# A change to a kernel

A Trainium2 kernel in Tile for eight cores. Each change is traced through the code before it is run; then its result is given, and at the end why.

## The inputs

From the reference program:

~~~python
D_MODEL = 1024
BATCH = 1
SEQ = 2048
DEPTH = 1
CHUNK = 64
CONV_A_GROUPS = 8
CONV_A_GROUP_DIM = D_MODEL // 16
CONV_A_DIM = CONV_A_GROUPS * CONV_A_GROUP_DIM
CONV_A_WIDTH = 3
DN_HEADS = 4
DN_HEAD_DIM = D_MODEL // 8
DN_DIM = DN_HEADS * DN_HEAD_DIM
DN_CONV_WIDTH = 4
MIX_DIM = CONV_A_DIM + DN_DIM
IN_PROJ_DIM = 3 * CONV_A_DIM + 4 * DN_DIM + 2 * DN_HEADS
N_GROUPS = 4
EXPERTS_PER_GROUP = 8
N_EXPERTS = N_GROUPS * EXPERTS_PER_GROUP
TOP_K = 2
EXPERT_FF = D_MODEL // 2
MOE_BLOCK = 128
EPS = 1e-6
kernel_name = "hybrid_conv_deltanet_hmoe_block"
_drawn_inputs = setup_float32
def setup_float32(seed: int = 0) -> dict:
    key = jax.random.key(0)
    ks = jax.random.split(key, 18)
    f32 = jnp.float32
    def normal(k, shape, scale):
        return jax.random.normal(k, shape, f32) * scale
    def gain(k, shape):
        return 1.0 + 0.05 * jax.random.normal(k, shape, f32)
    dt = jnp.exp(jax.random.uniform(ks[7], (DEPTH, DN_HEADS), f32, math.log(1e-3), math.log(1e-1)))
    return {
        "x": normal(ks[0], (BATCH, SEQ, D_MODEL), 1.0),
        "mix_norm_g": gain(ks[1], (DEPTH, D_MODEL)),
        "w_in": normal(ks[2], (DEPTH, D_MODEL, IN_PROJ_DIM), D_MODEL ** -0.5),
        "conv_a_w": normal(ks[3], (DEPTH, CONV_A_WIDTH, CONV_A_DIM), CONV_A_WIDTH ** -0.5),
        "conv_a_norm_g": gain(ks[4], (DEPTH, CONV_A_DIM)),
        "dn_conv_w": normal(ks[5], (DEPTH, DN_CONV_WIDTH, 3 * DN_DIM), DN_CONV_WIDTH ** -0.5),
        "dn_a_log": jnp.log(jax.random.uniform(ks[6], (DEPTH, DN_HEADS), f32, 1.0, 16.0)),
        "dn_dt_bias": dt + jnp.log(-jnp.expm1(-dt)),
        "dn_norm_g": gain(ks[8], (DEPTH, DN_HEAD_DIM)),
        "w_out": normal(ks[9], (DEPTH, MIX_DIM, D_MODEL), MIX_DIM ** -0.5),
        "ffn_norm_g": gain(ks[10], (DEPTH, D_MODEL)),
        "router_group_w": normal(ks[11], (DEPTH, D_MODEL, N_GROUPS), D_MODEL ** -0.5),
        "router_expert_w": normal(ks[12], (DEPTH, D_MODEL, N_EXPERTS), D_MODEL ** -0.5),
        "w_gate": normal(ks[13], (DEPTH, N_EXPERTS, D_MODEL, EXPERT_FF), D_MODEL ** -0.5),
        "w_up": normal(ks[14], (DEPTH, N_EXPERTS, D_MODEL, EXPERT_FF), D_MODEL ** -0.5),
        "w_down": normal(ks[15], (DEPTH, N_EXPERTS, EXPERT_FF, D_MODEL), EXPERT_FF ** -0.5),
        "final_norm_g": gain(ks[16], (D_MODEL,)),
    }
def setup_float32(seed=0):
    import zlib
    import numpy as np
    out = dict(_drawn_inputs(seed))
    spreads = {}
    factors = {}
    for name, (base, spread) in spreads.items():
        noise = np.random.default_rng([zlib.crc32(name.encode()), seed]).standard_normal(out[name].shape)
        drawn = base * np.exp(spread * noise) if base else spread * noise
        out[name] = __import__('jax').numpy.asarray(drawn.astype(out[name].dtype))
    for name, factor in factors.items():
        out[name] = (out[name] * factor).astype(out[name].dtype)
    return out
def setup_inputs():
    return {k: jnp.asarray(v).astype(jnp.bfloat16) for k, v in setup_float32(0).items()}
~~~

## The kernel

This version passes the check below. Parts that the changes do not touch are left out, as marked.

~~~python
import ml_dtypes
import numpy as np
import concourse.bass as bass
from concourse import mybir
from concourse.libnrt import ArmIdentity
from concourse.replica_groups import get_dma_mask_from_physical
from concourse.kernels.custom_comms.mesh import tile_mesh_allgather_device, tile_mesh_einops_device
F32 = mybir.dt.float32
BF = mybir.dt.bfloat16
I32 = mybir.dt.int32
U32 = mybir.dt.uint32
AF = mybir.ActivationFunctionType
OP = mybir.AluOpType
AX = mybir.AxisListType
GROUPS = [list(range(8))]
BIG = 1.0e30
EPS = 1e-6
def input_shard_spec():
    e = ("core_a", "core_b", "hbm")
    return {
        "w_gate": (None, e, None, None),
        "w_up": (None, e, None, None),
        "w_down": (None, e, None, None),
    }
ARMS = 128
PLACE = {ArmIdentity(k, n=ARMS).logical: ArmIdentity(k, n=ARMS).pa for k in range(ARMS)}
def _route(src, dst):
    return get_dma_mask_from_physical(PLACE[src].phys % ARMS, PLACE[dst].phys % ARMS)
# ... lines 29 to 52 left out
def kernel(tc, ins, outs):
    nc = tc.nc
    out = outs[0]
    V, S, T, G = nc.vector, nc.scalar, nc.tensor, nc.gpsimd
# ... lines 57 to 69 left out
    hall = [nc.dram_tensor(f"hall{w}", [1024, 1024], BF) for w in range(2)]
    part = [nc.dram_tensor(f"part{w}", [1024 + 128, 1024], BF) for w in range(2)]
    pid = nc.sync.partition_id()
    vpid = nc.vector.partition_id()
    def row128(ap):
        return ap.rearrange("(n p) -> n p", p=128)
    with (
        tc.sbuf_pool(name="keep", bufs=1) as keep,
        tc.psum_pool(name="ps", bufs=8) as psp,
    ):
        def ps(shape, dt=F32):
            return psp.tile(shape, dt, name="bank", tag="bank")
        onesb = keep.tile([128, 128], BF, name="onesb")
        V.memset(onesb[:], 1.0)
        identt = keep.tile([128, 131], BF, name="identt")
        G.dma_start(out=identt[:], in_=d_identb[:, :])
        identb = identt[:, 0:128]
        vecA = keep.tile([56, 128], BF, name="vecA")
# ... lines 88 to 90 left out
        xs = keep.tile([128, 2, 1024], BF, name="xs")
# ... lines 92 to 94 left out
        xh = keep.tile([3, 1024], BF, name="xh")
        nc.sync.dma_start(out=xh[:], in_=x[bass.ds((pid * 256 + 2045) % 2048, 3), :])
        core = keep.tile([128, 2], F32, name="core")
        nc.sync.dma_start(out=core[:], in_=d_core[bass.ds(pid, 1), :].to_broadcast([128, 2]))
        vecB = keep.tile([17, 128], BF, name="vecB")
# ... lines 100 to 102 left out
        eps_t = keep.tile([128, 4], F32, name="eps_t")
# ... lines 104 to 106 left out
        ones32 = keep.tile([128, 128], F32, name="ones32")
        V.memset(ones32[:], 1.0)
        sel = keep.tile([128, sel_np.shape[1]], F32, name="sel")
        ident = sel[:, 0:128]
        ucum = sel[:, 128:256]
        selb = keep.tile([128, selb_np.shape[1]], BF, name="selb")
# ... lines 113 to 117 left out
        small = keep.tile([128, small_np.shape[1]], F32, name="small")
        w_out = keep.tile([128, 8, 1024], BF, name="w_out", tag="wout")
        wr_b = keep.tile([128, 8, 36], BF, name="wr_b")
        gf8 = keep.tile([8, 128], BF, name="gf8")
        gfb = keep.tile([128, 1024], BF, name="gfb")
        gfin = keep.tile([128, 1024], BF, name="gfin")
        wmoe = {}
        def silu2(out, e, src):
            S.activation(e, src, AF.Tanh, scale=0.5)
            V.scalar_tensor_tensor(out, e, 1.0, src, OP.add, OP.mult)
        def behind(i, after, reason):
            if after is not None:
                tc.add_manual_dep(i.ins, after.ins.name, mybir.DependencyInfo(mybir.DependencyClass.Sync, mybir.DependencyReason.DATA), reason=reason)
        def load_moe(names, into=None, eng=nc.sync, after=None, **kw):
            for j, nm in enumerate(names):
                kind, m = nm[:2], int(nm[2])
                src = {"wg": "w_gate", "wu": "w_up", "wd": "w_down"}[kind]
                kt = 4 if kind == "wd" else 8
                if into is None:
                    wmoe[nm] = keep.tile([128, kt, 4096 // kt], BF, name=nm, **kw)[:]
                else:
                    wmoe[nm] = into[:, j * 4096:j * 4096 + 4096].rearrange("p (k f) -> p k f", k=kt)
                i = eng.dma_start(out=wmoe[nm], in_=ins[src][0, m].rearrange("(k p) f -> p k f", p=128))
                behind(i, after, "rows of the first wave go first")
        with tc.sbuf_pool(name="p1", bufs=1) as p1, tc.sbuf_pool(name="wk", bufs=2) as wk, tc.manual_schedule(engines={nc.scalar.engine, nc.tensor.engine, nc.sync.engine}):
            xq = p1.tile([96, 32], BF, name="xq")
            nc.sync.dma_start(out=xq[:], in_=x[bass.ds((pid * 256 + 2045) % 2048, 3), :].rearrange("r (p f) -> (r p) f", f=32))
            wba = p1.tile([128, 8, 8], BF, name="wba")
            nc.sync.dma_start(out=wba[:], in_=w_in[:, 3584:3592].rearrange("(k p) n -> p k n", p=128))
            adt = p1.tile([128, 2, 4], BF, name="adt")
# ... lines 148 to 151 left out
            zt = p1.tile([128, 1024], BF, name="zt")
            G.memset(zt[:], 0.0)
            wt = {}
            def load_w(g):
                wt[g] = keep.tile([128, 8, 512], BF, name="win", tag="win", bufs=3)
                nc.sync.dma_start(out=wt[g][:], in_=w_in[:, g * 512:(g + 1) * 512].rearrange("(k p) n -> p k n", p=128))
# ... lines 158 to 162 left out
            st = p1.tile([128, 4], F32, name="st")
            V.memset(st[:], 1.0)
            warm2 = ps([128, 512])
            junk = wk.tile([128, 1024], BF, name="junk", tag="rs")
            vT_ps = ps([128, 56], BF)
            T.transpose(vT_ps[:], vecA[:], identb[0:56, 0:56])
            vT = keep.tile([128, 56], F32, name="vT")
# ... lines 170 to 172 left out
            diagq = keep.tile([128, 4, 4, 128], BF, name="diagq", tag="x2")
            diagk = keep.tile([128, 4, 8, 128], BF, name="diagk", tag="t16")
            def diag(j, n):
                return diagq[:, j, n, :] if n < 4 else diagk[:, j, n - 4, :]
            def mk_diag(n, eng):
                for j in range(4):
                    eng.tensor_scalar(diag(j, n), identb, vT[:, 8 + j * 12 + n:9 + j * 12 + n], None, OP.mult)
            for n in (4, 5, 6, 7, 0, 1):
                mk_diag(n, G)
            hn = keep.tile([128, 2, 1024], BF, name="hn", tag="t8", bufs=1)
            hT = p1.tile([128, 8, 260], BF, name="hT")
            rh = p1.tile([128, 4], F32, name="rh")
            hmask = p1.tile([96, 3], F32, name="hmask")
# ... lines 186 to 190 left out
            jh = wk.tile([128, 1024], BF, name="jh", tag="oo")
            V.scalar_tensor_tensor(jh[:], xs[:, 1, :], 1.0, xs[:, 1, :], OP.mult, OP.mult, accum_out=st[:, 1:2])
            jq = p1.tile([96, 32], F32, name="jq")
# ... lines 194 to 213 left out
            hx = p1.tile([128, 8, 4], F32, name="hx")
            V.tensor_tensor(hx[:, :, 0:3], tph[:, :, 0:3], vT[:, 0:8].unsqueeze(2).to_broadcast([128, 8, 3]), OP.mult)
            V.scalar_tensor_tensor(hT[:, :, 0:3], hx[:, :, 0:3], core[:, 0:1], rh[:, 0:3].unsqueeze(1).to_broadcast([128, 8, 3]), OP.mult, OP.mult)
            def proj(g, m):
                pp = ps([128, 260])
                for k in range(8):
                    T.matmul(pp[:, 0:259], lhsT=wt[g][:, k, m * 128:(m + 1) * 128], rhs=hT[:, k, 0:259], start=(k == 0), stop=(k == 7))
                return pp
            qkv = p1.tile([128, 12, 256], BF, name="qkv")
            pjs = {}
            sqs = {}
            def conv_p(n):
                pjs[n] = proj(3 + n // 4, n % 4)
            def conv_cp(n):
                pp = pjs[n]
                pjs[n] = wk.tile([128, 260], BF, name="pj", bufs=4)
                S.copy(pjs[n][:, 0:259], pp[:, 0:259])
            def conv_a(n):
                conv_p(n)
                conv_cp(n)
            def conv_b(n):
                cp = ps([128, 256])
                for j in range(4):
                    T.matmul(cp[:], lhsT=diag(j, n), rhs=pjs[n][:, j:j + 256], start=(j == 0), stop=(j == 3))
                th = wk.tile([128, 260], F32, name="th", tag="th")[:, 0:256]
                silu2(qkv[:, n, :], th, cp[:])
                if n < 8:
                    sqs[n] = wk.tile([128, 256], BF, name="sq", bufs=4)
                    V.tensor_tensor(sqs[n][:], qkv[:, n, :], qkv[:, n, :], OP.mult)
            ssp = {}
            def conv_c(n):
                if n % 4 == 0:
                    ssp[n // 4] = ps([128, 2, 4])
                for t in range(2):
                    T.matmul(ssp[n // 4][:, t, n % 4:n % 4 + 1], lhsT=sqs[n][:, t * 128:(t + 1) * 128], rhs=onesb[:, 0:1], start=True, stop=True)
            sm = p1.tile([128, 24, 8], F32, name="sm")
            def col(i):
                return sm[:, i, :]
            def col3(i):
                return sm[:, i, :].rearrange("p (t h) -> p t h", t=2)
# ... lines 254 to 258 left out
            ea = p1.tile([128, 4], F32, name="ea")
# ... lines 260 to 292 left out
            conv_p(9)
            def zero_part(w):
                nc.sync.dma_start(out=part[w][0:1024, :].rearrange("(t p) d -> p t d", p=128), in_=zt[:].unsqueeze(1).to_broadcast([128, 8, 1024]))
            zero_part(0)
# ... lines 297 to 299 left out
            def split3(c):
                r3 = p1.tile([128, 3, 8], BF, name=f"r3_{c}")
                V.tensor_copy(r3[:, 0, :], col(c))
                V.tensor_tensor(col(tmp), col(c), r3[:, 0, :], OP.subtract)
                V.tensor_copy(r3[:, 1, :], col(tmp))
                V.tensor_tensor(r3[:, 2, :], col(tmp), r3[:, 1, :], OP.subtract)
                return r3
# ... lines 307 to 311 left out
            pxa = keep.tile([128, 4096], BF, name="pxa", tag="pxa")
            pxb = keep.tile([128, 4096], BF, name="pxb", tag="pxb")
            def sub(tl, lo, n):
                return tl[:, lo:lo + 8 * n].rearrange("p (u f) -> p u f", u=8)
            DT = sub(pxa, 3072, 128)
            D = sub(pxb, 0, 128)
# ... lines 318 to 320 left out
            kd = keep.tile([128, 8, 128], BF, name="kd", tag="t8", bufs=1)
            def bc(c, t):
                return sm[:, c, t * 4:t * 4 + 4].unsqueeze(2).to_broadcast([128, 4, 128])
            Ln_ = sub(pxa, 2048, 128)
            AT = p1.tile([128, 8, 128], BF, name="AT")
            qd = p1.tile([128, 8, 128], BF, name="qd")
            ee = p1.tile([128, 2, 4, 128], F32, name="ee", tag="t4")
# ... lines 328 to 354 left out
            def prep_k():
                S.activation(col(tmp2), col(tmp2), AF.Exp)
                V.tensor_tensor(col(skb), col(tmp2), col(beta), OP.mult)
                V.tensor_tensor(col(tmp), col(skd), col(R1c), OP.subtract)
                S.activation(col(egl), col(skd), AF.Exp)
                S.activation(col(skd), col(tmp), AF.Exp)
            def prep_kt(t):
                us = slice(t * 4, t * 4 + 4)
                kps = ps([128, 4, 128], BF)
                for h in range(4):
                    T.transpose(kps[:, h, :], qkv[:, 4 + h, t * 128:(t + 1) * 128], identb)
                V.tensor_tensor(vbk[:, us, 128:256], kps[:], bc(skb, t), OP.mult)
                V.tensor_tensor(kd[:, us, :], kps[:], bc(skd, t), OP.mult)
            def prep_v(t):
                us = slice(t * 4, t * 4 + 4)
                kps = ps([128, 4, 128], BF)
                for h in range(4):
                    T.transpose(kps[:, h, :], qkv[:, 8 + h, t * 128:(t + 1) * 128], identb)
                V.tensor_tensor(vbk[:, us, 0:128], kps[:], bc(hb, t), OP.mult)
            r2s = {}
            def prep_r_p(t):
                r2s[t] = ps([128, 4, 128])
                for h in range(4):
                    u = t * 4 + h
                    for j in range(3):
                        T.matmul(r2s[t][:, h, :], lhsT=R2s[0][:, j, u:u + 1].to_broadcast([128, 128]), rhs=identb, start=(j == 0), stop=(j == 2))
            def prep_r(t):
# ... lines 382 to 386 left out
                e2, e3 = ee[:, t], wk.tile([128, 4, 128], F32, name="e3", tag="oo")[:]
# ... lines 388 to 395 left out
            def prep_q(t):
                us = slice(t * 4, t * 4 + 4)
                tsl = slice(t * 128, (t + 1) * 128)
                qk = ps([128, 4, 128])
                for h in range(4):
                    T.matmul(qk[:, h, :], lhsT=qkv[:, 4 + h, tsl], rhs=qkv[:, h, tsl], start=True, stop=True)
                V.tensor_tensor(AT[:, us, :], qk[:], ee[:, t], OP.mult)
            z2 = p1.tile([128, 4, 256], BF, name="z2")
            def z_tile(m, pp=None):
                pp = pp or proj(6, m)
                th = wk.tile([128, 260], F32, name="th", tag="th")[:, 0:256]
                silu2(z2[:, m, :], th, pp[:, 3:259])
            fill = [lambda: z_tile(0), lambda: conv_b(8), lambda: conv_b(9), lambda: prep_kt(0), lambda: conv_b(10), lambda: prep_kt(1), lambda: conv_b(11),
                    lambda: prep_v(0), lambda: z_tile(1), lambda: prep_v(1), lambda: z_tile(2), lambda: z_tile(3)]
            def filler():
                if fill:
                    fill.pop(0)()
            prep_k()
            conv_cp(10)
            conv_cp(11)
            def halves(ap, s, odd):
                return ap.rearrange("p u (b o s) -> p u b o s", o=2, s=s)[:, :, :, 1 if odd else 0, :]
            for l in range(7):
                s = 1 << l
                if l:
                    Q = sub(pxb, 1024 + l % 3 * 1024, 128)
                    G.tensor_copy(Q, identb.unsqueeze(1).to_broadcast([128, 8, 128]))
                else:
                    Q = DT
                mask = halves(selb[:, 256 + l * 128:384 + l * 128].unsqueeze(1).to_broadcast([128, 4, 128]), s, True)
                iod = halves(identb.unsqueeze(1), s, True)[:, 0]
                for t in range(2):
                    us = slice(t * 4, t * 4 + 4)
                    pq = ps([128, 4, 64 // s, s])
                    for h in range(4):
                        u = t * 4 + h
                        T.matmul(pq[:, h], lhsT=Ln_[:, u, :], rhs=halves(DT[:, u:u + 1, :], s, True)[:, 0] if l else iod, start=True, stop=l > 0)
                        if not l:
                            T.matmul(pq[:, h], lhsT=identb, rhs=iod, start=False, stop=True)
                    V.tensor_tensor(halves(Q[:, us, :], s, True), pq[:], mask, OP.mult)
# ... lines 436 to 440 left out
                for t in range(2):
# ... lines 442 to 448 left out
                    if l < 6:
                        p3 = ps([128, 4, 64 // s, s])
                        for h in range(4):
                            u = t * 4 + h
                            T.matmul(p3[:, h], lhsT=Q[:, u, :], rhs=halves(D[:, u:u + 1, :], s, False)[:, 0], start=True, stop=True)
                        (S.copy if l else V.tensor_copy)(halves(D[:, us, :], s, False), p3[:])
                filler()
            while fill:
                filler()
            load_w(2)
            uw = p1.tile([128, 8, 256], BF, name="uw", tag="t4b")
            for u2 in (0, 2, 1, 3):
                pu = ps([128, 2, 256])
                for i in range(2):
                    u = u2 * 2 + i
                    T.matmul(pu[:, i, :], lhsT=DT[:, u, :], rhs=vbk[:, u, :], start=True, stop=True)
                S.copy(uw[:, u2 * 2:u2 * 2 + 2, :], pu[:])
            M0 = p1.tile([128, 4, 128], BF, name="M0")
            N0 = p1.tile([128, 4, 128], BF, name="N0")
            M1T = p1.tile([128, 4, 128], BF, name="M1T", tag="M1T")
# ... lines 469 to 481 left out
            mn = p1.tile([128, 4, 256], BF, name="mn", tag="yT")
            for h in range(4):
# ... lines 484 to 486 left out
                T.matmul(pm[:, 128:256], lhsT=kd[:, 4 + h, :], rhs=uw[:, 4 + h, 0:128], start=False, stop=True)
                (S.copy if h % 2 == 0 else V.tensor_copy)(mn[:, h, :], pm[:])
            mnall = keep.tile([128, 8, 1024], BF, name="mnall", tag="t16")
            tile_mesh_allgather_device(tc, mnall[:], mn[:].rearrange("p h f -> p (h f)"), "R p f -> S p R f", replica_groups=GROUPS)
            mnv = mnall[:].rearrange("p r (h f) -> p r h f", h=4)
            Sall = keep.tile([128, 8, 512], BF, name="Sall", tag="t8", bufs=1)
            V.memset(Sall[:, 0, :], 0.0)
            def s_step(r):
                psd = ps([128, 2, 128])
                psa = ps([128, 2, 128])
                for h in range(2, 4):
                    T.matmul(psa[:, h - 2, :], lhsT=identb, rhs=mnv[:, r, h, 128:256], start=True, stop=False)
                    T.matmul(psa[:, h - 2, :], lhsT=mnv[:, r, h, 0:128], rhs=Sall[:, r, h * 128:(h + 1) * 128], start=False, stop=True)
                for h in range(2):
                    T.matmul(psd[:, h, :], lhsT=mnv[:, r, h, 0:128], rhs=Sall[:, r, h * 128:(h + 1) * 128], start=True, stop=True)
                S.copy(Sall[:, r + 1, 256:512].rearrange("p (h f) -> p h f", h=2), psa[:])
                V.tensor_tensor(Sall[:, r + 1, 0:256].rearrange("p (h f) -> p h f", h=2), psd[:], mnv[:, r, 0:2, 128:256], OP.add)
# ... lines 504 to 515 left out
            vB = keep.tile([128, 17], F32, name="vB")
            V.tensor_copy(vB[:], vB_ps[:])
            yc = [p1.tile([128, 4, 128], F32, name=f"yc{t}") for t in range(2)]
            phs = {}
            def a_hc_p(m2, t, g):
                pp = ps([128, 2, 131])
                for i in range(2):
                    m = m2 * 2 + i
                    for k in range(8):
                        T.matmul(pp[:, i, :], lhsT=wt[g][:, k, m * 128:(m + 1) * 128], rhs=hT[:, k, t * 128:t * 128 + 131], start=(k == 0), stop=(k == 7))
                phs[m2, t, g] = pp
            def a_hc_v(m2, t):
                ac = wk.tile([128, 2, 131], F32, name="ac", tag="th")
                S.copy(ac[:], phs[m2, t, 2][:])
                ch = wk.tile([128, 2, 131], F32, name="ch", tag="th")
                pin(t, V.tensor_tensor(ch[:], phs[m2, t, 0][:], ac[:], OP.mult))
                for i in range(2):
                    m = m2 * 2 + i
                    if t:
                        S.activation(yc[t][:, m, :], ch[:, i, 1:129], AF.Copy, scale=vB[:, m:m + 1])
                    else:
                        V.tensor_scalar(yc[t][:, m, :], ch[:, i, 1:129], vB[:, m:m + 1], None, OP.mult)
                    for j in range(1, 3):
                        V.scalar_tensor_tensor(yc[t][:, m, :], ch[:, i, 1 + j:129 + j], vB[:, 4 * j + m:4 * j + m + 1], yc[t][:, m, :], OP.mult, OP.add)
            def a_hc(m2, t):
                a_hc_p(m2, t, 0)
                a_hc_p(m2, t, 2)
                a_hc_v(m2, t)
            def pin(t, ins):
                if t:
                    tc.keep_in_program_order(ins)
            pbs = {}
            def a_b_p(t):
                pbs[t] = ps([128, 4, 128])
                for m in range(4):
                    for k in range(8):
                        T.matmul(pbs[t][:, m, :], lhsT=wt[1][:, k, m * 128:(m + 1) * 128], rhs=hT[:, k, 3 + t * 128:131 + t * 128], start=(k == 0), stop=(k == 7))
            def a_b_v(t):
                V.tensor_tensor(yc[t][:], yc[t][:], pbs[t][:], OP.mult)
            def a_b(t):
                a_b_p(t)
                a_b_v(t)
            def rstd_bc(src, n, lhs):
                sq = wk.tile([128, 4, 128], BF, name="sqn")
                S.activation(sq[:], src, AF.Square)
                pv = ps([128, 4, 128])
                T.matmul(pv[:], lhsT=lhs, rhs=sq[:], start=True, stop=True)
                def rest():
                    rs = wk.tile([128, 4, 128], F32, name="rs", tag="rs")
                    S.activation(rs[:], pv[:], AF.Ln, scale=1.0 / n, bias=eps_t[:, 0:1])
                    S.activation(rs[:], rs[:], AF.Exp, scale=-0.5)
                    return rs
                return rest
            def a_norm(t):
                rs = rstd_bc(yc[t][:], 64.0, blkb)()
                for m in range(4):
                    V.scalar_tensor_tensor(yT[:, m, t * 128:t * 128 + 128], yc[t][:, m, :], vB[:, 12 + m:13 + m], rs[:, m, :], OP.mult, OP.mult)
            yT = p1.tile([128, 8, 256], BF, name="yT", tag="yT")
            def lnq_cols():
                S.activation(col3(lnq), ssp[0][:], AF.Ln, bias=eps_t[:, 1:2])
                V.scalar_tensor_tensor(col(R2c), col(lnq), -0.5, col(Gc), OP.mult, OP.add)
                V.tensor_scalar(col(R2c), col(R2c), float(np.log(128.0 ** -0.5)), None, OP.add)
                return split3(R2c)
            BT = p1.tile([128, 2, 4, 128], BF, name="BT")
            Sin = p1.tile([128, 4, 128], BF, name="Sin")
            b1 = p1.tile([128, 4, 128], BF, name="b1", tag="M1T")
            hg = p1.tile([128, 1], F32, name="hg")
            V.tensor_scalar(hg[:], vB[:, 16:17], 0.5, None, OP.mult)
            def map_q(t):
                pb = ps([128, 4, 128])
                for h in range(4):
                    T.matmul(pb[:, h, :], lhsT=uw[:, t * 4 + h, 128:256], rhs=AT[:, t * 4 + h, :], start=True, stop=True)
                V.tensor_tensor(b1[:] if t else BT[:, 0], qd[:, t * 4:t * 4 + 4, :], pb[:], OP.subtract)
            def map_q2():
                pc = ps([128, 4, 128])
                for h in range(4):
                    T.matmul(pc[:, h, :], lhsT=M0[:, h, :], rhs=b1[:, h, :], start=True, stop=True)
                S.copy(BT[:, 1], pc[:])
            pos = {}
            def heads(t):
                pos[t] = ps([128, 4, 128])
                for h in range(4):
                    T.matmul(pos[t][:, h, :], lhsT=uw[:, t * 4 + h, 0:128], rhs=AT[:, t * 4 + h, :], start=True, stop=False)
                    if t:
                        T.matmul(pos[t][:, h, :], lhsT=N0[:, h, :], rhs=b1[:, h, :], start=False, stop=False)
                    T.matmul(pos[t][:, h, :], lhsT=Sin[:, h, :], rhs=BT[:, t, h, :], start=False, stop=True)
            def heads_out(t, rs):
                oo = wk.tile([128, 4, 128], F32, name="oo", tag="oo")
                V.scalar_tensor_tensor(oo[:], pos[t][:], hg[:, 0:1], rs[:], OP.mult, OP.mult)
                V.tensor_tensor(yT[:, 4:8, t * 128:t * 128 + 128], oo[:], z2[:, :, t * 128:t * 128 + 128], OP.mult)
            x2 = keep.tile([128, 2, 1024], F32, name="x2", tag="x2")
            xo = {}
            def out_proj(t, nh, ks):
                fresh = (t, nh) not in xo
                if fresh:
                    xo[t, nh] = ps([128, 512])
                for k in ks:
                    T.matmul(xo[t, nh][:], lhsT=yT[:, k, t * 128:(t + 1) * 128], rhs=w_out[:, k, nh * 512:(nh + 1) * 512], start=(fresh and k == ks[0]), stop=(not fresh and k == ks[-1]))
                if not fresh:
                    V.tensor_tensor(x2[:, t, nh * 512:(nh + 1) * 512], xo[t, nh][:], xs[:, t, nh * 512:(nh + 1) * 512], OP.add)
            st2 = keep.tile([128, 2], F32, name="st2")
            gfT = keep.tile([128, 8], F32, name="gfT")
            wr = keep.tile([128, 8, 36], F32, name="wr")
            lg = keep.tile([128, 2, 40], F32, name="lg")
            metaA = [keep.tile([128, 8, 4], F32, name=f"metaA{w}") for w in range(2)]
            def route_w():
                gps2 = ps([128, 128], BF)
                T.transpose(gps2[:, 0:8], gf8[:], identb[0:8, 0:8])
                V.tensor_copy(gfT[:], gps2[:, 0:8])
                V.tensor_tensor(wr[:], wr_b[:], gfT[:].unsqueeze(2).to_broadcast([128, 8, 36]), OP.mult)
                V.memset(lg[:], -BIG)
            def route(t, xT, junk2, pool):
                for kh in range(2):
                    tp = ps([128, 4, 128])
                    for k in range(4):
                        T.transpose(tp[:, k, :], x2[:, t, (kh * 4 + k) * 128:(kh * 4 + k + 1) * 128], ident)
                    if kh == 0:
                        V.tensor_copy(xT[:, kh * 4:kh * 4 + 4, :], tp[:])
                    else:
                        S.copy(xT[:, kh * 4:kh * 4 + 4, :], tp[:])
                S.activation(junk2, x2[:, t, :], AF.Square, accum_out=st2[:, t:t + 1])
                S.activation(st2[:, t:t + 1], st2[:, t:t + 1], AF.Ln, scale=1.0 / 1024, bias=eps_t[:, 0:1])
                S.activation(st2[:, t:t + 1], st2[:, t:t + 1], AF.Exp, scale=-0.5)
                yield
                pl = ps([128, 36])
                for k in range(8):
                    T.matmul(pl[:], lhsT=xT[:, k, :], rhs=wr[:, k, :], start=(k == 0), stop=(k == 7))
                V.tensor_scalar(lg[:, t, 0:4], pl[:, 0:4], st2[:, t:t + 1], None, OP.mult)
                V.tensor_scalar(lg[:, t, 8:40], pl[:, 4:36], st2[:, t:t + 1], None, OP.mult)
                meta = pool.tile([128, 4], F32, name="meta", bufs=1)
                m8 = pool.tile([128, 8], F32, name="m8", bufs=1)
                i8 = pool.tile([128, 8], U32, name="i8", bufs=1)
                sc = pool.tile([128, 8], F32, name="sc", bufs=1)
                V.max(m8[:], lg[:, t, 0:8])
                V.max_index(i8[:], m8[:], lg[:, t, 0:8])
                V.tensor_copy(sc[:, 0:1], i8[:, 0:1])
                V.tensor_scalar(sc[:, 1:2], m8[:, 0:1], -1.0, None, OP.mult)
                eg = pool.tile([128, 4], F32, name="eg", bufs=1)
                S.activation(eg[:], lg[:, t, 0:4], AF.Exp, bias=sc[:, 1:2], accum_out=sc[:, 2:3])
                ml = pool.tile([128, 32], F32, name="ml", bufs=1)
                V.tensor_scalar(ml[:], small[:, 48:80], sc[:, 0:1], -BIG, OP.not_equal, OP.mult)
                V.tensor_tensor(ml[:], ml[:], lg[:, t, 8:40], OP.add)
                v8 = pool.tile([128, 8], F32, name="v8", bufs=1)
                j8 = pool.tile([128, 8], U32, name="j8", bufs=1)
                V.max(v8[:], ml[:])
                V.max_index(j8[:], v8[:], ml[:])
                V.tensor_tensor(sc[:, 4:5], v8[:, 1:2], v8[:, 0:1], OP.subtract)
                yield
                S.activation(sc[:, 5:6], sc[:, 4:5], AF.Exp)
                V.tensor_copy(meta[:, 0:2], j8[:, 0:2])
                V.tensor_scalar(sc[:, 6:7], sc[:, 5:6], 1.0, sc[:, 2:3], OP.add, OP.mult)
                V.reciprocal(meta[:, 2:3], sc[:, 6:7])
                V.tensor_tensor(meta[:, 3:4], meta[:, 2:3], sc[:, 5:6], OP.mult)
                tile_mesh_einops_device(tc, metaA[t][:], meta[:], repeat="R p f -> S p R f", replica_groups=GROUPS, stream="meta")
                yield
            def send(t):
                h2 = xs[:, t, :]
                tc.keep_in_program_order(V.scalar_tensor_tensor(h2, x2[:, t, :], st2[:, t:t + 1], gfb[:], OP.mult, OP.mult))
                tile_mesh_einops_device(tc, hall[t][:, :].rearrange("(r p) d -> p r d", r=8), h2, repeat="R p d -> S p R d", replica_groups=GROUPS, stream="h")
            npass = keep.tile([1, 2], I32, name="npass")
            rows = keep.tile([1, 2], I32, name="rows")
            first = {}
            def slots(w, pool):
                mv = metaA[w][:].rearrange("p r f -> p f r")
                le = pool.tile([128, 2, 8], F32, name="le", bufs=1)
                first[w] = V.tensor_scalar(le[:], mv[:, 0:2, :], core[:, 1:2], None, OP.subtract)
                eq = pool.tile([128, 2, 4, 8], F32, name="eq", **({"tag": "sq", "bufs": 4} if pool is wk else {"bufs": 1}))
# ... lines 683 to 685 left out
                msk = pool.tile([128, 32], BF, name="msk", bufs=1)
# ... lines 687 to 690 left out
                tot = pool.tile([128, 2, 32], F32, name="tot", **({"tag": "sq", "bufs": 4} if pool is wk else {"bufs": 1}))
                V.tensor_copy(tot[:].rearrange("p a f -> p (a f)"), pr[:])
                inc = pool.tile([128, 32], F32, name="inc", bufs=1)
                V.tensor_tensor_scan(inc[:], small[:, 0:32], tot[:, 1, :], 0.0, OP.mult, OP.add)
                rk = pool.tile([128, 32], F32, name="rk", bufs=1)
                V.tensor_tensor(rk[:], inc[:], tot[:, 1, :], OP.subtract)
                V.tensor_tensor(rk[:], rk[:], tot[:, 0, :], OP.add)
                rsel = pool.tile([128, 2, 32], F32, name="rsel", **({"tag": "sq", "bufs": 4} if pool is wk else {"bufs": 1}))
                V.tensor_tensor(rsel[:], eqf, rk[:].unsqueeze(1).to_broadcast([128, 2, 32]), OP.mult)
                rc = keep.tile([128, 2, 8], F32, name=f"rc{w}")
                V.tensor_reduce(rc[:], rsel[:].rearrange("p c (m r) -> p c r m", m=4), AX.X, OP.add)
                ghi = pool.tile([128, 2, 8], BF, name="ghi", bufs=1)
                V.tensor_copy(ghi[:], mv[:, 2:4, :])
                glo = pool.tile([128, 2, 8], F32, name="glo", bufs=1)
                V.tensor_tensor(glo[:], mv[:, 2:4, :], ghi[:], OP.subtract)
                rv = keep.tile([128, 16, 4, 4], BF, name=f"rv{w}")
# ... lines 707 to 709 left out
                used = pool.tile([1, 4], F32, name="used", bufs=1)
                V.tensor_scalar(used[:], inc[0:1].rearrange("p (m r) -> p m r", r=8)[:, :, 7], 128.0, -1.0, OP.min, OP.add)
                V.tensor_scalar(used[:], used[:], 0.0, None, OP.max)
                usei = pool.tile([1, 4], I32, name="usei", bufs=1)
# ... lines 714 to 718 left out
                cmx = pool.tile([128, 1], F32, name="cmx", bufs=1)
                V.tensor_reduce(cmx[:], inc[:].rearrange("p (m r) -> p m r", r=8)[:, :, 7], AX.X, OP.max)
                over = pool.tile([128, 7], F32, name="over", bufs=1)
                V.tensor_scalar(over[:], small[:, 33:40], cmx[:, 0:1], None, OP.is_lt)
                ovs = pool.tile([128, 1], F32, name="ovs", bufs=1)
                V.tensor_reduce(ovs[:], over[:], AX.X, OP.add)
                V.tensor_copy(npass[:, w:w + 1], ovs[0:1, :])
                return rc, rv
            def table(rc, rv, ob, pool, sfx=""):
                for i in range(16):
# ... lines 729 to 732 left out
                sl = pool.tile([128, 4, 4], F32, name="sl" + sfx, bufs=1)
                V.tensor_copy(sl[:], pi[:])
                id1 = pool.tile([128, 4], F32, name="id1" + sfx, bufs=1)
                V.scalar_tensor_tensor(id1[:], sl[:, 0, :], -1.0, sl[:, 1, :], OP.add, OP.add)
                gidx = (pool if sfx == "x" else keep).tile([128, 4], I32, name="gidx" + sfx)
                V.tensor_scalar(gidx[:], id1[:], 0.0, None, OP.max)
                emp = pool.tile([128, 4], F32, name="emp" + sfx, bufs=1)
                V.tensor_scalar(emp[:], id1[:], 0.0, small[:, 80:81], OP.is_lt, OP.mult)
                sidx = (pool if sfx == "x" else keep).tile([128, 4], I32, name="sidx" + sfx)
                V.tensor_tensor(sidx[:], id1[:], emp[:], OP.add)
                gat = (pool if sfx == "x" else keep).tile([128, 4], F32, name="gat" + sfx)
                V.tensor_tensor(gat[:], sl[:, 2, :], sl[:, 3, :], OP.add)
                V.tensor_scalar(gat[:], gat[:], 0.5, None, OP.mult)
                return gidx, sidx, gat
            last = {}
            def gather(w, m, gidx, X):
                last[w] = G.indirect_dma_start(out=X, out_offset=None, in_=hall[w][:, :], in_offset=bass.IndirectOffsetOnAxis(ap=gidx[:, m:m + 1].bitcast(U32), axis=0))
                return X
            for i in range(6):
                if i < 4:
# ... lines 753 to 778 left out
            late = keep.tile([128, 8192], BF, name="late", tag="t16")
            load_moe(["wu2", "wd2"], into=late)
            scr = keep.tile([128, 4096], BF, name="scr", tag="pxb")
            xT0 = scr[:, 0:2048].bitcast(F32).rearrange("p (k f) -> p k f", k=8)
            ob0 = scr[:, 2048:4096].rearrange("p (i f) -> p i f", i=16)
            junk0 = wk.tile([128, 1024], BF, name="junk0", tag="rs")
            rt = route(0, xT0, junk0[:], wk)
            next(rt)
            prep_r_p(1)
            next(rt)
            next(rt)
            send(0)
            a_hc_p(1, 1, 0)
# ... lines 792 to 804 left out
            X0 = keep.tile([128, 4, 1024], BF, name="X0", tag="t8", bufs=1)
            Xs = {(0, m): gather(0, m, tab[0][0], X0[:, m, :]) for m in range(4)}
            heads_out(1, rs1)
            for nh in range(2):
# ... lines 809 to 817 left out
            zero_part(1)
        with tc.sbuf_pool(name="p2", bufs=1) as p2, tc.sbuf_pool(name="w2", bufs=2) as w2, tc.manual_schedule(engines={nc.scalar.engine, nc.tensor.engine, nc.gpsimd.engine}):
            shapes = {(w, m): T.shape_register(w * 4 + m) for w in range(2) for m in range(4)}
            zrow = p2.tile([1, 128], BF, name="zrow")
            G.memset(zrow[:], 0.0)
            def load_shapes(w):
                n = nc.values_load(rows[0:1, w:w + 1], engines=(nc.tensor.engine,), min_val=0, max_val=2 ** 31 - 1)
                T.move_shape([shapes[w, m] for m in range(4)], [[(1, ((n >> (7 * m)) & 127) + 1)] for m in range(4)])
            def gate_up(w, m, X, shape=None):
                def live(ap):
                    return ap if shape is None else ap.shape_from_register(shape)
                XT = w2.tile([128, 8, 128], BF, name="XT")
                for kh in range(2):
                    tp = ps([128, 4, 128], BF)
                    for k in range(4):
                        T.transpose(tp[:, k, :], X[:, (kh * 4 + k) * 128:(kh * 4 + k + 1) * 128], identb)
                    (V.tensor_copy if kh else S.copy)(XT[:, kh * 4:kh * 4 + 4, :], tp[:])
                pg = ps([128, 4, 128])
                pu = ps([128, 4, 128])
                if shape is not None:
                    for pp in (pg, pu):
                        T.matmul(pp[:], lhsT=zrow[:], rhs=zrow[:].unsqueeze(1).to_broadcast([1, 4, 128]), start=True, stop=True)
                for wn, pp in ((f"wg{m}", pg), (f"wu{m}", pu)):
                    for f in range(4):
                        for k in range(8):
                            T.matmul(live(pp[:, f, :]), lhsT=wmoe[wn][:, k, f * 128:(f + 1) * 128], rhs=live(XT[:, k, :]), start=(k == 0), stop=(k == 7))
                th = w2.tile([128, 4, 128], F32, name="th2")
                S.activation(th[:], pg[:], AF.Tanh, scale=0.5)
                V.scalar_tensor_tensor(th[:], th[:], 1.0, pg[:], OP.add, OP.mult)
                act = w2.tile([128, 4, 128], BF, name="act", bufs=3)
                V.tensor_tensor(act[:], th[:], pu[:], OP.mult)
                return act
            def down(w, m, act, sidx, gat):
                y = w2.tile([128, 1024], BF, name="y", bufs=4)
                for nh in range(2):
                    py = ps([128, 512])
                    for f in range(4):
                        T.matmul(py[:], lhsT=act[:, f, :], rhs=wmoe[f"wd{m}"][:, f, nh * 512:(nh + 1) * 512], start=(f == 0), stop=(f == 3))
                    if nh == 0:
                        S.activation(y[:, 0:512], py[:], AF.Copy, scale=gat[:, m:m + 1])
                    else:
                        V.tensor_scalar(y[:, 512:1024], py[:], gat[:, m:m + 1], None, OP.mult)
                G.indirect_dma_start(out=part[w][:, :], out_offset=bass.IndirectOffsetOnAxis(ap=sidx[:, m:m + 1].bitcast(U32), axis=0), in_=y[:], in_offset=None, compute_op=OP.add)
            def overflow(w, rc, rv):
                n = nc.values_load(npass[0:1, w:w + 1], min_val=0, max_val=7)
                with tc.If(n > 0):
                    with tc.For_i(0, n, 1):
                        V.tensor_scalar(rc[:], rc[:], -128.0, None, OP.add)
                        gi, si, ga = table(rc, rv, w2.tile([128, 16, 128], BF, name="ob", tag="ob"), w2, "x")
                        with tc.For_i(0, 4, 1) as m:
                            wgu = keep.tile([128, 2, 8, 512], BF, name="wgu", tag="wout")
                            buf = p2.tile([128, 8192], BF, name="buf", tag="finA")
                            wd = buf[:, 0:4096].rearrange("p (k f) -> p k f", k=4)
                            X = buf[:, 4096:5120]
                            XT = buf[:, 5120:6144].rearrange("p (k f) -> p k f", k=8)
                            act = buf[:, 6144:6656]
                            actT = buf[:, 6656:7168].rearrange("p (k f) -> p k f", k=4)
                            y = buf[:, 7168:8192]
                            for j, (dst, src) in enumerate(((wgu[:, 0], "w_gate"), (wgu[:, 1], "w_up"), (wd, "w_down"))):
                                nc.sync.dma_start(out=dst, in_=ins[src][0, bass.ds(m, 1)].rearrange("e (k p) f -> p (e k) f", p=128))
                            cix = w2.tile([128, 2], I32, name="cix")
                            cga = w2.tile([128, 1], F32, name="cga")
                            V.tensor_copy(cix[:, 0:1], gi[:, bass.ds(m, 1)])
                            V.tensor_copy(cix[:, 1:2], si[:, bass.ds(m, 1)])
                            V.tensor_copy(cga[:], ga[:, bass.ds(m, 1)])
                            G.indirect_dma_start(out=X, out_offset=None, in_=hall[w][:, :], in_offset=bass.IndirectOffsetOnAxis(ap=cix[:, 0:1].bitcast(U32), axis=0))
                            tp = ps([128, 8, 128], BF)
                            for k in range(8):
                                T.transpose(tp[:, k, :], X[:, k * 128:(k + 1) * 128], identb)
                            V.tensor_copy(XT, tp[:])
                            pp = [ps([128, 512]), ps([128, 512])]
                            for j in range(2):
                                for k in range(8):
                                    T.matmul(pp[j][:], lhsT=XT[:, k, :], rhs=wgu[:, j, k, :], start=(k == 0), stop=(k == 7))
                            th = X.bitcast(F32)
                            S.activation(th, pp[0][:], AF.Tanh, scale=0.5)
                            V.scalar_tensor_tensor(th, th, 1.0, pp[0][:], OP.add, OP.mult)
                            V.tensor_tensor(act, th, pp[1][:], OP.mult)
                            tq = ps([128, 4, 128], BF)
                            for f in range(4):
                                T.transpose(tq[:, f, :], act[:, f * 128:(f + 1) * 128], identb)
                            V.tensor_copy(actT, tq[:])
                            for nh in range(2):
                                py = ps([128, 512])
                                for f in range(4):
                                    T.matmul(py[:], lhsT=actT[:, f, :], rhs=wd[:, f, nh * 512:(nh + 1) * 512], start=(f == 0), stop=(f == 3))
                                V.tensor_scalar(y[:, nh * 512:(nh + 1) * 512], py[:], cga[:, 0:1], None, OP.mult)
                            G.indirect_dma_start(out=part[w][:, :], out_offset=bass.IndirectOffsetOnAxis(ap=cix[:, 1:2].bitcast(U32), axis=0), in_=y, in_offset=None, compute_op=OP.add)
            def warm(n):
                pw = ps([128, 512])
                for i in range(n):
                    T.matmul(pw[:], lhsT=onesb[:], rhs=onesb[:].unsqueeze(1).to_broadcast([128, 4, 128]), start=True, stop=True)
            rcvs = {}
            def combine(w):
                rcvs[w] = keep.tile([128, 2, 8, 512], BF, name="rcv", tag=("wout", "t16")[w])
                rcv = rcvs[w]
                with tc.collective(replica_groups=GROUPS, shared_outs=[rcv[:, nh] for nh in range(2)], sems=2, stream=f"a2a{w}") as cc:
                    incs = [cc.remote_dma_broadcast_einops(rcv[:, nh], part[w][0:1024, nh * 512:(nh + 1) * 512], remote_sem=cc.sems[nh], rearrange="R (S p) d -> S p R d", sizes={"p": 128}) for nh in range(2)]
                    for nh in range(2):
                        cc.wait_inc(cc.sems[nh], incs[nh], acquire=[rcv[:, nh]])
            st3 = p2.tile([128, 4], F32, name="st3")
            def final(t):
                rcv = rcvs[t]
                tc.keep_in_program_order(S.preload_act_table_set("natural_log_exp_and_others"))
                for nh in range(2):
# ... lines 923 to 926 left out
                    junk3 = w2.tile([128, 512], BF, name="junk3", tag="ob")
# ... lines 928 to 931 left out
                fin = w2.tile([128, 2, 512], BF, name="fin", tag="fin")
                if t == 0:
                    finA = p2.tile([128, 2, 8, 512], BF, name="finA", tag="finA")
                    dst = [finA[:, nh] for nh in range(2)]
                else:
                    dst = [keep.tile([128, 8, 512], BF, name="finB", tag="win", bufs=3)[:] for nh in range(2)]
                for nh in range(2):
                    V.scalar_tensor_tensor(fin[:, nh], x2[:, t, nh * 512:(nh + 1) * 512], st3[:, 2:3], gfin[:, nh * 512:(nh + 1) * 512], OP.mult, OP.mult)
                with tc.collective(replica_groups=GROUPS, shared_outs=dst, sems=2, stream=f"f{t}") as cc:
                    for arm in tc.SwitchCoreId([mybir.EngineType.Pool], n=ARMS):
                        me = arm.logical % 8
                        root = arm.logical - me
                        if me:
                            to = PLACE[root]
                            for nh in range(2):
                                cc.remote_dma(dst[nh][:, me, :], fin[:, nh], remote_sem=cc.sems[nh], pid=to.pnc, routing_id=to.rid, dma_engine_mask=_route(arm.logical, root))
                        else:
                            cc.wait_entry_barrier(synchronizes=dst)
                            for nh in range(2):
# ... lines 951 to 957 left out
            xT1 = w2.tile([128, 8, 128], F32, name="xT", tag="ob")
            junk1 = w2.tile([128, 1024], BF, name="junk2", tag="fin")
            acts = {}
            rt = route(1, xT1, junk1[:], w2)
            next(rt)
            acts[0, 0] = gate_up(0, 0, Xs[0, 0], shapes[0, 0])
            next(rt)
            next(rt)
            send(1)
            acts[0, 1] = gate_up(0, 1, Xs[0, 1], shapes[0, 1])
            seq = [(w, m) for w in range(2) for m in range(4)]
            for i in range(8):
                w, m = seq[i]
                if i > 0 and i + 1 < 8:
                    acts[seq[i + 1]] = gate_up(*seq[i + 1], Xs[seq[i + 1]], shapes[seq[i + 1]])
                if i == 1:
                    rcv1 = slots(1, w2)
                if i == 2:
                    tab.append(table(*rcv1, w2.tile([128, 16, 128], BF, name="ob", tag="ob"), w2, "1"))
                    for j in range(4):
                        Xs[1, j] = gather(1, j, tab[1][0], w2.tile([128, 1024], BF, name="X", bufs=4)[:])
# ... lines 979 to 989 left out
~~~

## The check

Each version is built for the chip and then run in the instruction-level simulator with its race detector on. The run must end, and the outputs must be finite and agree with the reference within bounds. A version can fail by a data race, a semaphore race, a deadlock, NaN or inf, wrong values, a read of memory that it has not written, or a refusal by the build. The simulator fills memory that was never written with NaN and refuses most reads of bytes that still belong to an earlier tile. Tile gives a tile its slot at its first write; tiles of one tag take their slots in the order in which the code first writes them, while other ready work may be reordered; a deadlock over slots is found when the kernel is built.

## Change 1, to the kernel above

~~~diff
--- before.py
+++ after.py
@@ -633,6 +633,7 @@
                         V.tensor_copy(xT[:, kh * 4:kh * 4 + 4, :], tp[:])
                     else:
                         S.copy(xT[:, kh * 4:kh * 4 + 4, :], tp[:])
+                yield
                 S.activation(junk2, x2[:, t, :], AF.Square, accum_out=st2[:, t:t + 1])
                 S.activation(st2[:, t:t + 1], st2[:, t:t + 1], AF.Ln, scale=1.0 / 1024, bias=eps_t[:, 0:1])
                 S.activation(st2[:, t:t + 1], st2[:, t:t + 1], AF.Exp, scale=-0.5)
@@ -778,11 +779,13 @@
                 out_proj(0, nh, range(4, 8))
             late = keep.tile([128, 8192], BF, name="late", tag="t16")
             load_moe(["wu2", "wd2"], into=late)
+            zero_part(1)
             scr = keep.tile([128, 4096], BF, name="scr", tag="pxb")
             xT0 = scr[:, 0:2048].bitcast(F32).rearrange("p (k f) -> p k f", k=8)
             ob0 = scr[:, 2048:4096].rearrange("p (i f) -> p i f", i=16)
             junk0 = wk.tile([128, 1024], BF, name="junk0", tag="rs")
             rt = route(0, xT0, junk0[:], wk)
+            next(rt)
             next(rt)
             prep_r_p(1)
             next(rt)
@@ -815,7 +818,6 @@
                 out_proj(1, nh, range(4))
             load_moe(["wg2"], after=last[0], tag="pxb")
             load_moe(["wg3", "wu3", "wd3"], after=last[0], tag="win", bufs=3)
-            zero_part(1)
         with tc.sbuf_pool(name="p2", bufs=1) as p2, tc.sbuf_pool(name="w2", bufs=2) as w2, tc.manual_schedule(engines={nc.scalar.engine, nc.tensor.engine, nc.gpsimd.engine}):
             shapes = {(w, m): T.shape_register(w * 4 + m) for w in range(2) for m in range(4)}
             zrow = p2.tile([1, 128], BF, name="zrow")
@@ -823,18 +825,24 @@
             def load_shapes(w):
                 n = nc.values_load(rows[0:1, w:w + 1], engines=(nc.tensor.engine,), min_val=0, max_val=2 ** 31 - 1)
                 T.move_shape([shapes[w, m] for m in range(4)], [[(1, ((n >> (7 * m)) & 127) + 1)] for m in range(4)])
-            def gate_up(w, m, X, shape=None):
-                def live(ap):
-                    return ap if shape is None else ap.shape_from_register(shape)
+            gbank = [ps([128, 4, 128]) for _ in range(4)]
+            XTs = {}
+            def gate_up_t(w, m, X):
                 XT = w2.tile([128, 8, 128], BF, name="XT")
                 for kh in range(2):
                     tp = ps([128, 4, 128], BF)
                     for k in range(4):
                         T.transpose(tp[:, k, :], X[:, (kh * 4 + k) * 128:(kh * 4 + k + 1) * 128], identb)
                     (V.tensor_copy if kh else S.copy)(XT[:, kh * 4:kh * 4 + 4, :], tp[:])
-                pg = ps([128, 4, 128])
-                pu = ps([128, 4, 128])
-                if shape is not None:
+                XTs[w, m] = XT
+            def gate_up(w, m, X, shape):
+                def live(ap):
+                    return ap.shape_from_register(shape)
+                if (w, m) not in XTs:
+                    gate_up_t(w, m, X)
+                XT = XTs[w, m]
+                pg, pu = gbank[m % 2 * 2:m % 2 * 2 + 2]
+                if (w, m) in ((0, 0), (0, 1)):
                     for pp in (pg, pu):
                         T.matmul(pp[:], lhsT=zrow[:], rhs=zrow[:].unsqueeze(1).to_broadcast([1, 4, 128]), start=True, stop=True)
                 for wn, pp in ((f"wg{m}", pg), (f"wu{m}", pu)):
@@ -960,8 +968,11 @@
             acts = {}
             rt = route(1, xT1, junk1[:], w2)
             next(rt)
+            gate_up_t(0, 0, Xs[0, 0])
+            next(rt)
+            next(rt)
             acts[0, 0] = gate_up(0, 0, Xs[0, 0], shapes[0, 0])
-            next(rt)
+            gate_up_t(0, 1, Xs[0, 1])
             next(rt)
             send(1)
             acts[0, 1] = gate_up(0, 1, Xs[0, 1], shapes[0, 1])
~~~

### Trace

1. Hunks in order.
 - `route`: a `yield` between the xT copies and the Square/Ln/Exp on `st2`.
 - First wave: `zero_part(1)` moves to just after `load_moe(["wu2", "wd2"], into=late)`; one more `next(rt)`.
 - End of p1: the old `zero_part(1)` goes.
 - p2: `gbank`, four [128,4,128] F32 tiles (512 fp32 = 2 KiB, one bank each) of tag "bank", bufs=8; dictionary `XTs`; `gate_up` split into `gate_up_t` (transposes, XT) and the matmuls. The zero matmuls are limited to (0,0) and (0,1); `shape` loses its default.
 - Second wave: `gate_up_t(0,0)`, two nexts, `gate_up(0,0)`, `gate_up_t(0,1)`, one next, `send(1)`, `gate_up(0,1)`.

2. Does every generator still reach its end? `route` now yields four times: after the copies, after `st2`, after `V.tensor_tensor(sc[:, 4:5], ...)`, after the meta all-gather. Wave 0 calls next twice, then `prep_r_p(1)`, then twice: four. Wave 1 calls 1 + 2 + 1: four. `send(0)` and `send(1)` both follow the fourth, so `st2[:, t:t+1]` is written before `send` reads it. The logits part, which reads `st2`, runs in the third next, after the second wrote it.

3. `zero_part(1)` earlier: does anything touch `part[1]` or `zt` wrongly? `zt` is written by `G.memset(zt[:], 0.0)` well before, and `zero_part(0)` already reads it. The first other access to `part[1]` is the `compute_op=OP.add` scatter in `down(1, m)` or `overflow(1, ...)`, both in p2 and both after the zeroing in program order. The ordering is a tracked DRAM write-after-write, and it is the same edge that existed with the old position. DMAs on one queue do not order each other's writes, but the semaphore wait from that edge does.

4. Could the move block the sync queue? That engine is in program order in p1. The `late` load before it waits for tag "t16" (`mnall`) to be read out by the state steps, printed before. `zero_part(1)` itself needs only `zt` and fresh DRAM, so it adds time, not a new wait on later work. Later sync DMAs in the omitted lines wait longer only.

5. Slots of "bank". `gbank` calls `ps` early, but a slot is taken at first write: tiles 0 and 1 at `gate_up(0,0)`, tiles 2 and 3 at `gate_up(0,1)`. Their last accessors are `gate_up(1,2)` and `gate_up(1,3)`, so from (0,1) on four of the eight slots are held and four circulate. Do four suffice? `gate_up_t` uses two tp, each freed after one copy. `down` uses two py, each freed after one scaling. `warm` uses one. `route(1)` is past its transposes and `pl` by then.

6. Overflow with four slots. Printed order in the inner body: tp (freed by `V.tensor_copy(XT, tp[:])`), pp[0] and pp[1] live together, tq while they end, then py twice. At most pp, pp, tq plus one older tile overlap: four at most, and every release depends only on instructions ahead of the next first write. An edge of the loop drains too. `table` has an unseen PSUM tile, read by `V.tensor_copy(sl[:], pi[:])` before the inner loop starts. No cycle arises. `final` and `slots` are partly left out; they cannot be counted.

7. In-order engines in wave 1. Tensor order: route tp ×2, tp(0,0) ×2, `pl`, zero matmuls, (0,0) matmuls, tp(0,1) ×2, zeros, (0,1) matmuls. Scalar order: copy to xT, copy to XT, Square/Ln/Exp, Exp for `eg`, Tanh(0,0), copy to XT(0,1), Exp for `sc`, Tanh(0,1). Each scalar instruction waits on tensor or vector work that precedes it in both lists: `eg` needs `lg`, which needs `pl`, and that precedes the matmuls of (0,0). No crossing.

8. Could the pinned vector instruction in `send(1)` close a cycle across cores? It now follows the S copy of XT(0,1), through `meta` and the Exp for `sc` behind that copy in the scalar order, and that copy needs the gather of `X0[:, 1, :]`, which needs every core's `send(0)`. That `send(0)` is in p1 and depends on nothing in wave 1. Streams "meta" and "h" keep their order. Closed.

9. XT, tag in w2 with bufs=2. First writes: (0,0), (0,1), (0,2), and so on. XT(0,2) at i=1 reuses the slot of (0,0), whose matmul readers come earlier on the tensor queue. `gate_up(0,0)` finds (0,0) in `XTs`, (0,1) likewise; the other six call `gate_up_t` themselves. All printed callers pass a shape.

10. Dropped zeroing: what do the dead columns hold? The zero matmul for (0,0) fills banks 0 and 1 over 128 partitions × 512 columns, and (0,1) fills 2 and 3 (`m % 2 * 2`). For (0,2), with say n=70 live columns, columns 70..127 of each f keep zeros or (0,0) values: written and finite. (1,3) keeps values from any earlier odd m. No NaN read.

11. Do those stale columns leak? `T.matmul(py[:], lhsT=act[:, f, :], ...)` maps column c of `act` to row c of `py` alone. The register is min(count,128)−1 from `used`, floored at 0, plus 1, so every filled slot is live. Empty slots have `gat` = 0 from empty table sums, and their `sidx` is moved by `emp` to the extra rows of `part`. Stale times zero is zero, as zeros gave. Magnitudes are ordinary activations, so no inf × 0.

12. Accumulation bits. Each f starts with `start=(k == 0)`, which clears the bank's written bits but not data, as the Trainium skill's PSUM page states. f=0 is finished before f=1 starts, so clearing its bits harms nothing; k=1..7 use the same live columns as k=0, whose bits are set. Removing the zero matmul removes no needed `first_mm`.

13. Reuse of a bank: (0,2) writes bank 0 after Tanh and the one vector reader of it in (0,0). Is the wait still there now that no release separates them? It is the same tile, so the write-after-read is tracked per tile and bank. The readers precede `gate_up(0,2)` in program order. Reads and writes of one bank from two engines therefore do not coincide.

14. Operands are legal: matmuls write PSUM, copies are on S and V, zrow and onesb are unchanged; SBUF does not grow.

15. Weighing: the riskiest new access is the full-width read of `pg`/`pu` over columns the current expert did not write; `if (w, m) in ((0, 0), (0, 1))` with all four banks covered, and zero `gat`, close it. The residual doubt is the four-slot pressure around the overflow loop and the omitted tail. A pass is the forecast.

Verdict before the run: it passes the check (chance of passing: 83 in 100).

### Result

The version deadlocked.

~~~text
concourse.bass_interp.DeadlockException: Deadlock detected!
Tile bank_2518 (needed by I-2487, BassTileConditionalBlock from kernel.py::871) is waiting for a slot of tag 'bank' (without tag= or offset=, a tile's tag is its name) of pool 'ps' (bufs=8); only 4 of that tag's slots are held (by bank_1838, bank_1839, bank_1840, bank_1841), but this control-flow block can't start until as many are free as its body uses.
If the tiles on a line above must be live at the same time, raise bufs= for their tag or give some of them another tag.
Core 0, ins I-2626, InstTensorLoad from kernel.py::870 deadlocked waiting for instruction I-2487, BassTileConditionalBlock from kernel.py::871 to start in instruction I-2626
Core 0, ins I-2627, InstTensorLoad from kernel.py::870 deadlocked waiting for instruction I-2487, BassTileConditionalBlock from kernel.py::871 to start in instruction I-2627
Core 0, ins I-2639, BassTileConditionalBlock from kernel.py::871 deadlocked waiting for instruction I-2552, BassTileBranchHintPlaceholder from kernel.py::875 to start in instruction I-2639
Core 0, ins I-2639, BassTileConditionalBlock from kernel.py::871 deadlocked waiting for instruction I-2549, BassTileBranchHintPlaceholder from kernel.py::875 to start in instruction I-2639
Core 0, ins I-2639, BassTileConditionalBlock from kernel.py::871 deadlocked waiting for instruction I-2546, InstTensorTensor from kernel.py::745 to start in instruction I-2639
Core 0, ins I-2639, BassTileConditionalBlock from kernel.py::871 deadlocked waiting for instruction I-2502, InstTensorScalarPtr from kernel.py::730 to start in instruction I-2639
Core 0, ins I-2639, BassTileConditionalBlock from kernel.py::871 deadlocked waiting for instruction I-2628, InstTensorLoad from kernel.py::870 to start in instruction I-2639
Core 0, ins I-2639, BassTileConditionalBlock from kernel.py::871 deadlocked waiting for instruction I-2562, InstDMACopy from kernel.py::885 to start in instruction I-2639
~~~

## Trying a fix

The block I-2487, `with tc.If(n > 0):` in `overflow`, needs bank_2518, but of the 8 "bank" slots bank_1838 to bank_1841 hold four. Those are the `gbank` tiles, which the change keeps until `gate_up(1, 3)`; the block is likely that of `overflow(0, ...)`, emitted before it. The block starts only when all the slots its body uses are free. Its printed tiles are `tp`, two `pp`, `tq` and two `py`, and `table` adds likely one: seven against four. It waits for a release that lies behind it. A repair can lower the block's need without shortening `gbank`. Both `pp` and both `py` can live in the four `gbank` tiles, leaving three.

~~~diff
--- before.py
+++ after.py
@@ -894,5 +894,5 @@
                                 T.transpose(tp[:, k, :], X[:, k * 128:(k + 1) * 128], identb)
                             V.tensor_copy(XT, tp[:])
-                            pp = [ps([128, 512]), ps([128, 512])]
+                            pp = [gbank[j][:].rearrange("p f c -> p (f c)") for j in range(2)]
                             for j in range(2):
                                 for k in range(8):
@@ -907,5 +907,5 @@
                             V.tensor_copy(actT, tq[:])
                             for nh in range(2):
-                                py = ps([128, 512])
+                                py = gbank[2 + nh][:].rearrange("p f c -> p (f c)")
                                 for f in range(4):
                                     T.matmul(py[:], lhsT=actT[:, f, :], rhs=wd[:, f, nh * 512:(nh + 1) * 512], start=(f == 0), stop=(f == 3))
~~~

The block now asks for at most about three new slots with four free, whether its tiles are counted in total or at their peak. Earlier `gate_up` reads of `gbank` are tracked, and the loop leaves finite values there, so dead columns stay harmless. A hidden second fault remains possible. Chance of passing: 80 in 100.

The patched version passed the check.

The pass confirms that lowering the block's demand is enough, with `gbank` and both earlier moves kept. It does not show where `overflow(0, ...)` stands; the tries guess that. The patched version was not run on a chip. The patch cures the fault, but `gbank` is now also used inside `overflow`. Letting `tp` and `tq` share one tile would not do alone: it leaves five printed tiles against four free slots.

## Why change 1 failed

A Tile `If` is scheduled as one discrete unit, and by the message's rule its slots must be free before it starts. The printed tiles never need more than two slots at once, `pp` with `pp` or `py` with `py`, which four free slots would serve. The failure therefore speaks for a count of all the body's tiles. Before the change `pg` and `pu` were made per call and released after their readers, so all eight slots could come free ahead of the block.

On a chip. The build stops while the instructions are being ordered, so no program exists and nothing reaches a chip.

The trace in hindsight. Step 6 failed. It says of the inner body "four at most, and every release depends only on instructions ahead of the next first write", and "No cycle arises". That treats the block as straight-line code that takes slots one at a time. Counting the printed `ps` calls of the body and comparing the sum with the four free slots of step 5 would have raised the deadlock.

Its overlap count was also loose. `tp` is dead after `V.tensor_copy(XT, tp[:])`, which the `pp` matmuls need, and `tq` is first written only after `act`, which follows the last reads of both `pp`. So `tq` does not overlap them.

Step 5's "four circulate" was right but was tested only against `gate_up_t`, `down` and `warm`. Step 15 named "four-slot pressure around the overflow loop" as residual doubt and still forecast a pass. Steps 10 and 11 hold in the patched version too: the loop leaves other finite values in the dead columns of `gbank`, and the zero `gat` still removes them.

To carry over. When a change keeps pool tiles alive across a Tile `If` or loop, count every tile of that tag that takes its slot in the block's body, and compare the sum with the slots left free, since (where the body uses no more than `bufs` tiles of the tag) the block starts only when that many are free. Tiles that were first written before the block, as `gbank` in the patched version, already hold their slots and are not part of the sum.
